# A change to a kernel

A Trainium2 kernel in Tile for eight cores. Each change is traced through the code before it is run; then its result is given, and at the end why.

## The reference

~~~python
import jax, jax.numpy as jnp
from jax import lax
import numpy as np
D_MODEL = 1024
BATCH = 1
SEQ = 1024
DEPTH = 1
SB_HEADS = 8
SB_HEAD_DIM = 64
SB_WIDTH = SB_HEADS * SB_HEAD_DIM
Q_BLOCK = 128
CONV_GROUPS = 8
CONV_GROUP_DIM = 64
CONV_WIDTH = CONV_GROUPS * CONV_GROUP_DIM
CONV_KSIZE = 3
N_BRANCHES = 2
N_GROUPS = 4
EXPERTS_PER_GROUP = 8
N_EXPERTS = N_GROUPS * EXPERTS_PER_GROUP
TOP_K_IN_GROUP = 2
D_EXPERT = 256
NORM_EPS = 1e-6
IN_SIZES = (SB_WIDTH, SB_WIDTH, SB_WIDTH, CONV_WIDTH, CONV_WIDTH, CONV_WIDTH, D_MODEL, D_MODEL)
IN_PROJ_WIDTH = sum(IN_SIZES)
IN_SPLITS = tuple(int(s) for s in np.cumsum(IN_SIZES)[:-1])
kernel_name = "hybrid_stickbreak_shortconv_hmoe"
def rms_norm(x, g):
    xf = x.astype(jnp.float32)
    y = xf * lax.rsqrt(jnp.mean(xf * xf, axis=-1, keepdims=True) + NORM_EPS)
    return (y * g.astype(jnp.float32)).astype(x.dtype)
def stick_breaking_attention(q, k, v):
    B, H, S, dh = q.shape
    n_blocks = S // Q_BLOCK
    scale = SB_HEAD_DIM ** -0.5
    kf = k.astype(jnp.float32)
    vf = v.astype(jnp.float32)
    key_pos = jnp.arange(S)
    def one_block(i):
        start = i * Q_BLOCK
        qb = lax.dynamic_slice_in_dim(q, start, Q_BLOCK, axis=2).astype(jnp.float32)
        z = jnp.einsum('bhqd,bhkd->bhqk', qb, kf) * scale
        q_pos = start + jnp.arange(Q_BLOCK)
        mask = key_pos[None, :] < q_pos[:, None]
        neg_log_1m_beta = jnp.where(mask, jax.nn.softplus(z), 0.0)
        tail = lax.cumsum(neg_log_1m_beta, axis=3, reverse=True) - neg_log_1m_beta
        a = jnp.where(mask, jnp.exp(jax.nn.log_sigmoid(z) - tail), 0.0)
        return jnp.einsum('bhqk,bhkd->bhqd', a, vf)
    out = lax.map(one_block, jnp.arange(n_blocks))
    out = jnp.transpose(out, (1, 0, 3, 2, 4)).reshape(B, S, H * dh)
    return out.astype(q.dtype)
def short_conv_mixer(b_gate, c_gate, u, conv_w):
    S = u.shape[1]
    cu = c_gate * u
    cu_pad = jnp.pad(cu, ((0, 0), (CONV_KSIZE - 1, 0), (0, 0)))
    y = conv_w[0] * cu_pad[:, 0:S]
    for j in range(1, CONV_KSIZE):
        y = y + conv_w[j] * cu_pad[:, j:j + S]
    return b_gate * y
def hierarchical_moe(h, w_rg, b_rg, w_re, b_re, w_gate, w_up, w_down):
    N = h.shape[0]
    hf = h.astype(jnp.float32)
    g_logits = hf @ w_rg.astype(jnp.float32) + b_rg.astype(jnp.float32)
    g_prob = jax.nn.softmax(g_logits, axis=-1)
    _, g_idx = lax.top_k(g_logits, 1)
    g_w = jnp.take_along_axis(g_prob, g_idx, axis=-1)
    e_logits = (hf @ w_re.astype(jnp.float32) + b_re.astype(jnp.float32)).reshape(N, N_GROUPS, EXPERTS_PER_GROUP)
    e_in_group = jnp.take_along_axis(e_logits, g_idx[:, :, None], axis=1)[:, 0]
    top_v, top_i = lax.top_k(e_in_group, TOP_K_IN_GROUP)
    top_w = jax.nn.softmax(top_v, axis=-1)
    within = jnp.sum(jax.nn.one_hot(top_i, EXPERTS_PER_GROUP, dtype=jnp.float32) * top_w[..., None], axis=1)
    combine = (jax.nn.one_hot(g_idx[:, 0], N_GROUPS, dtype=jnp.float32)[:, :, None]
               * within[:, None, :] * g_w[:, :, None]).astype(h.dtype)
    y = jnp.zeros_like(h)
    for g in range(N_GROUPS):
        sl = slice(g * EXPERTS_PER_GROUP, (g + 1) * EXPERTS_PER_GROUP)
        act = jax.nn.silu(jnp.einsum('nd,edf->nef', h, w_gate[sl])) * jnp.einsum('nd,edf->nef', h, w_up[sl])
        act = act * combine[:, g, :, None]
        y = y + jnp.einsum('nef,efd->nd', act, w_down[sl])
    return y
def setup_float32(seed: int = 0) -> dict:
    key = jax.random.key(0)
    ks = jax.random.split(key, 20)
    f32 = jnp.float32
    nrm = lambda k, shape, fan_in: jax.random.normal(k, shape, f32) * (fan_in ** -0.5)
    gain = lambda k, shape: 1.0 + 0.05 * jax.random.normal(k, shape, f32)
    return {
        "x": jax.random.normal(ks[0], (BATCH, SEQ, D_MODEL), f32),
        "norm_mix_g": gain(ks[1], (DEPTH, D_MODEL)),
        "w_in": nrm(ks[2], (DEPTH, D_MODEL, IN_PROJ_WIDTH), D_MODEL),
        "q_norm_g": gain(ks[3], (DEPTH, SB_HEAD_DIM)),
        "k_norm_g": gain(ks[4], (DEPTH, SB_HEAD_DIM)),
        "conv_w": nrm(ks[5], (DEPTH, CONV_KSIZE, CONV_WIDTH), CONV_KSIZE),
        "w_sb_branch": nrm(ks[6], (DEPTH, SB_WIDTH, D_MODEL), SB_WIDTH),
        "w_conv_branch": nrm(ks[7], (DEPTH, CONV_WIDTH, D_MODEL), CONV_WIDTH),
        "w_out": nrm(ks[8], (DEPTH, D_MODEL, D_MODEL), D_MODEL),
        "norm_ffn_g": gain(ks[9], (DEPTH, D_MODEL)),
        "w_router_group": nrm(ks[10], (DEPTH, D_MODEL, N_GROUPS), D_MODEL),
        "b_router_group": 0.01 * jax.random.normal(ks[11], (DEPTH, N_GROUPS), f32),
        "w_router_expert": nrm(ks[12], (DEPTH, D_MODEL, N_EXPERTS), D_MODEL),
        "b_router_expert": 0.01 * jax.random.normal(ks[13], (DEPTH, N_EXPERTS), f32),
        "w_gate_e": nrm(ks[14], (DEPTH, N_EXPERTS, D_MODEL, D_EXPERT), D_MODEL),
        "w_up_e": nrm(ks[15], (DEPTH, N_EXPERTS, D_MODEL, D_EXPERT), D_MODEL),
        "w_down_e": nrm(ks[16], (DEPTH, N_EXPERTS, D_EXPERT, D_MODEL), D_EXPERT),
    }
def reference_float32(x, norm_mix_g, w_in, q_norm_g, k_norm_g, conv_w, w_sb_branch, w_conv_branch,
              w_out, norm_ffn_g, w_router_group, b_router_group, w_router_expert,
              b_router_expert, w_gate_e, w_up_e, w_down_e):
    B, S, D = x.shape
    for l in range(DEPTH):
        h = rms_norm(x, norm_mix_g[l])
        proj = h @ w_in[l]
        q, k, v, c_b, c_c, c_u, g_a, g_b = jnp.split(proj, IN_SPLITS, axis=-1)
        q = rms_norm(q.reshape(B, S, SB_HEADS, SB_HEAD_DIM), q_norm_g[l]).transpose(0, 2, 1, 3)
        k = rms_norm(k.reshape(B, S, SB_HEADS, SB_HEAD_DIM), k_norm_g[l]).transpose(0, 2, 1, 3)
        v = v.reshape(B, S, SB_HEADS, SB_HEAD_DIM).transpose(0, 2, 1, 3)
        branch_a = stick_breaking_attention(q, k, v) @ w_sb_branch[l]
        branch_b = short_conv_mixer(c_b, c_c, c_u, conv_w[l]) @ w_conv_branch[l]
        merged = jax.nn.sigmoid(g_a) * branch_a + jax.nn.sigmoid(g_b) * branch_b
        x = x + merged @ w_out[l]
        h2 = rms_norm(x, norm_ffn_g[l]).reshape(B * S, D)
        y = hierarchical_moe(h2, w_router_group[l], b_router_group[l], w_router_expert[l],
                             b_router_expert[l], w_gate_e[l], w_up_e[l], w_down_e[l])
        x = x + y.reshape(B, S, D)
    return x
_drawn_inputs = setup_float32
def setup_float32(seed=0):
    import zlib
    import numpy as np
    out = dict(_drawn_inputs(seed))
    spreads = {}
    factors = {'q_norm_g': 2.741, 'k_norm_g': 3.267, 'b_router_group': 4.12, 'b_router_expert': 3.675}
    for name, (base, spread) in spreads.items():
        noise = np.random.default_rng([zlib.crc32(name.encode()), seed]).standard_normal(out[name].shape)
        drawn = base * np.exp(spread * noise) if base else spread * noise
        out[name] = __import__('jax').numpy.asarray(drawn.astype(out[name].dtype))
    for name, factor in factors.items():
        out[name] = (out[name] * factor).astype(out[name].dtype)
    return out
def setup_inputs():
    return {k: jnp.asarray(v).astype(jnp.bfloat16) for k, v in setup_float32(0).items()}
def reference(**inputs):
    out = reference_float32(**{k: v.astype(jnp.float32) for k, v in inputs.items()})
    return jax.tree.map(lambda v: v.astype(jnp.bfloat16), out)
~~~

## The kernel

This version passes the check below.

~~~python
import numpy as np
import ml_dtypes
from concourse import mybir
import concourse.bass as bass
BF = mybir.dt.bfloat16
F32 = mybir.dt.float32
U32 = mybir.dt.uint32
ACT = mybir.ActivationFunctionType
ALU = mybir.AluOpType
AX = mybir.AxisListType
GROUPS = [list(range(8))]
C = 24
HC = C // 2
NE = 4
EC = NE * C
EPS = 1e-6
BIG = 1e30
def input_shard_spec():
    cores = ("core_a", "core_b", "hbm")
    return {
        "w_gate_e": (None, cores, None, None),
        "w_up_e": (None, cores, None, None),
        "w_down_e": (None, cores, None, None),
    }
def _consts():
    i = np.arange(128)
    ident = np.eye(128)
    maskneg = np.where(i[None, :] < i[:, None], 0.0, -BIG)
    s1 = (i[None, :] == i[:, None] + 1) * 1.0
    s2 = (i[None, :] == i[:, None] + 2) * 1.0
    c1 = (i[None, :] + 128 == i[:, None] + 1) * 1.0
    c2 = (i[None, :] + 128 == i[:, None] + 2) * 1.0
    upper = (i[:, None] < i[None, :]) * 1.0
    iota32 = np.broadcast_to(np.arange(32)[None, :], (128, 32))
    iotac = np.broadcast_to(np.arange(1, C + 1)[None, :], (128, C))
    t = np.concatenate([ident, maskneg, s1, s2, c1, c2, upper, iota32, iotac], axis=1)
    return np.ascontiguousarray(t.astype(ml_dtypes.bfloat16))
def kernel(tc, ins, outs):
    nc = tc.nc
    out = outs[0]
    x_d = ins["x"][0]
    w_in = ins["w_in"][0]
    pid = nc.sync.partition_id()
    with tc.sbuf_pool(name="per", bufs=1) as per, tc.sbuf_pool(name="wk", bufs=2) as wk:
        pha_cm = tc.sbuf_pool(name="pha", bufs=1)
        pha = pha_cm.__enter__()
        wka_cm = tc.sbuf_pool(name="wka", bufs=2)
        wka = wka_cm.__enter__()
        cst_np = _consts()
        cst_d = nc.inline_tensor(cst_np, name="cst_tab")
        cst = per.tile([128, cst_np.shape[1]], BF, name="cst")
        nc.scalar.dma_start(out=cst[:], in_=cst_d[:, :])
        ident = cst[:, 0:128]
        maskneg = cst[:, 128:256]
        sh = [ident, cst[:, 256:384], cst[:, 384:512]]
        ca = [None, cst[:, 512:640], cst[:, 640:768]]
        upper = cst[:, 768:896]
        iota32 = cst[:, 896:928]
        iotac = cst[:, 928:928 + C]
        idf = per.tile([128, 128], F32, name="idf")
        nc.gpsimd.tensor_copy(idf[:], ident)
        nhalf = per.tile([128, 16], F32, name="nhalf")
        nc.gpsimd.memset(nhalf[:], -0.5)
        x_sb = pha.tile([128, 8, 1024], BF, name="x_sb")
        w1 = pha.tile([128, 8, 6, 64], BF, name="w1")
        w2 = pha.tile([128, 8, 2, 128], BF, name="w2")
        gm = per.tile([128, 8], BF, name="gm")
        for t in range(2):
            nc.sync.dma_start(out=x_sb[:, t, :], in_=x_d[t * 128:(t + 1) * 128, :])
        nc.scalar.dma_start(out=gm[:], in_=ins["norm_mix_g"][0].rearrange("(k p) -> p k", p=128))
        w1v = w_in[:, 0:3072].rearrange("(k p) (j c) -> p k j c", p=128, c=512)
        for k in range(8):
            nc.sync.dma_start(out=w1[:, k, :, :], in_=w1v[:, k, :, bass.ds(pid * 64, 64)])
        for t in range(2, 8):
            nc.sync.dma_start(out=x_sb[:, t, :], in_=x_d[t * 128:(t + 1) * 128, :])
        gq = per.tile([64, 2], BF, name="gq")
        nc.scalar.dma_start(out=gq[:, 0:1], in_=ins["q_norm_g"].rearrange("o d -> d o"))
        nc.scalar.dma_start(out=gq[:, 1:2], in_=ins["k_norm_g"].rearrange("o d -> d o"))
        cw = pha.tile([128, 3, 64], BF, name="cw")
        nc.sync.dma_start(
            out=cw[:],
            in_=ins["conv_w"][0][:, bass.ds(pid * 64, 64)].unsqueeze(0).to_broadcast([128, 3, 64]),
        )
        w2v = w_in[:, 3072:5120].rearrange("(k p) (j c) -> p k j c", p=128, c=1024)
        for j in range(2):
            nc.sync.dma_start(out=w2[:, :, j, :], in_=w2v[:, :, j, bass.ds(pid * 128, 128)])
        xo = per.tile([128, 1024], BF, name="xo")
        nc.sync.dma_start(out=xo[:], in_=x_d[bass.ds(pid * 128, 128), :])
        wbr = per.tile([128, 8, 1024], BF, name="wbr")
        nc.sync.dma_start(out=wbr[0:64, :, :], in_=ins["w_sb_branch"][0].rearrange("(h p) n -> p h n", p=64))
        nc.sync.dma_start(out=wbr[64:128, :, :], in_=ins["w_conv_branch"][0].rearrange("(h p) n -> p h n", p=64))
        wo = per.tile([128, 8, 1024], BF, name="wo")
        nc.sync.dma_start(out=wo[:], in_=ins["w_out"][0].rearrange("(k p) n -> p k n", p=128))
        wr = per.tile([128, 8, 36], BF, name="wr")
        nc.sync.dma_start(out=wr[:, :, 0:4], in_=ins["w_router_group"][0].rearrange("(k p) n -> p k n", p=128))
        nc.sync.dma_start(out=wr[:, :, 4:36], in_=ins["w_router_expert"][0].rearrange("(k p) n -> p k n", p=128))
        g2 = per.tile([128, 8], BF, name="g2")
        nc.sync.dma_start(out=g2[:], in_=ins["norm_ffn_g"][0].rearrange("(k p) -> p k", p=128))
        br = per.tile([128, 36], BF, name="br")
        nc.sync.dma_start(out=br[:, 0:4], in_=ins["b_router_group"][:, :].to_broadcast([128, 4]))
        nc.sync.dma_start(out=br[:, 4:36], in_=ins["b_router_expert"][:, :].to_broadcast([128, 32]))
        wg = per.tile([128, NE, 8, 256], BF, name="wg")
        wu = per.tile([128, NE, 8, 256], BF, name="wu")
        wd = per.tile([128, NE, 2, 1024], BF, name="wd")
        for e in range(NE):
            nc.sync.dma_start(out=wg[:, e], in_=ins["w_gate_e"][0, e].rearrange("(k p) f -> p k f", p=128))
            nc.sync.dma_start(out=wu[:, e], in_=ins["w_up_e"][0, e].rearrange("(k p) f -> p k f", p=128))
            nc.sync.dma_start(out=wd[:, e], in_=ins["w_down_e"][0, e].rearrange("(k p) n -> p k n", p=128))
        gmf = per.tile([128, 8], F32, name="gmf")
        nc.vector.tensor_copy(gmf[:], gm[:])
        gqf = per.tile([64, 2], F32, name="gqf")
        nc.vector.tensor_copy(gqf[:], gq[:])
        gqk = per.tile([64, 1], F32, name="gqk")
        nc.vector.tensor_scalar(gqk[:], gqf[:, 0:1], gqf[:, 1:2], 0.125, ALU.mult, ALU.mult)
        for k in range(8):
            nc.vector.tensor_scalar(w1[:, k], w1[:, k], gmf[:, k:k + 1], None, ALU.mult)
        ssx = per.tile([128, 8], F32, name="ssx")
        rx = per.tile([128, 8], F32, name="rx")
        xT = pha.tile([128, 8, 8, 128], BF, name="xT")
        pj = pha.tile([128, 8, 6, 64], BF, name="pj")
        qn = pha.tile([128, 8, 2, 64], BF, name="qn")
        qT = pha.tile([64, 1024], BF, name="qT")
        kT = pha.tile([64, 1024], BF, name="kT")
        sg = per.tile([128, 8, 256], BF, name="sg")
        so = per.tile([128, 8, 128], BF, name="so")
        gt = per.tile([128, 8, 256], BF, name="gt")
        ro = per.tile([128, 8, 128], BF, name="ro")
        x1 = per.tile([128, 1024], F32, name="x1")
        with tc.psum_pool(name="psz", bufs=2) as psz, tc.psum_pool(name="psm", bufs=2) as psm, \
                tc.psum_pool(name="pst", bufs=2) as pst:
            for t in range(8):
                junk = wka.tile([128, 1024], BF, name="junk")
                nc.scalar.activation(junk[:], x_sb[:, t, :], ACT.Square, accum_out=ssx[:, t:t + 1])
                nc.vector.tensor_scalar(rx[:, t:t + 1], ssx[:, t:t + 1], 1.0 / 1024, EPS, ALU.mult, ALU.add)
                nc.gpsimd.tensor_tensor(rx[:, t:t + 1], rx[:, t:t + 1], nhalf[:, 0:1], ALU.pow)
                pt = pst.tile([128, 8, 128], BF, name="pt")
                for k in range(8):
                    nc.tensor.transpose(pt[:, k, :], x_sb[:, t, k * 128:(k + 1) * 128], ident)
                nc.vector.tensor_copy(xT[:, t], pt[:])
                pp = psm.tile([128, 512], F32, name="pp")
                for k in range(8):
                    nc.tensor.matmul(pp[:, 0:384], xT[:, t, k, :], w1[:, k].rearrange("p j c -> p (j c)"),
                                     start=(k == 0), stop=(k == 7))
                nc.scalar.mul(pj[:, t].rearrange("p j c -> p (j c)"), pp[:, 0:384], rx[:, t:t + 1])
                sq = wka.tile([128, 2, 64], F32, name="sq")
                nc.gpsimd.tensor_tensor(sq[:], pj[:, t, 0:2, :], pj[:, t, 0:2, :], ALU.mult)
                sn = wka.tile([128, 2], F32, name="sn")
                nc.vector.tensor_reduce(sn[:], sq[:], AX.X, ALU.add)
                nc.vector.tensor_scalar(sn[:], sn[:], 1.0 / 64, EPS, ALU.mult, ALU.add)
                nc.gpsimd.tensor_tensor(sn[:], sn[:], nhalf[:, 0:2], ALU.pow)
                for j in range(2):
                    nc.vector.tensor_scalar(qn[:, t, j, :], pj[:, t, j, :], sn[:, j:j + 1], None, ALU.mult)
                pq = pst.tile([128, 8, 128], BF, name="pt")
                for j in range(2):
                    nc.tensor.transpose(pq[0:64, j, :], qn[:, t, j, :], ident)
                nc.scalar.mul(qT[:, t * 128:(t + 1) * 128], pq[0:64, 0, :], gqk[:, 0:1])
                nc.vector.tensor_copy(kT[:, t * 128:(t + 1) * 128], pq[0:64, 1, :])
                L = (t + 1) * 128
                zp = psz.tile([128, 1024], F32, name="zp")
                for n0 in range(0, L, 512):
                    n1 = min(L, n0 + 512)
                    last = n1 == L
                    nc.tensor.matmul(zp[:, n0:n1], qT[:, t * 128:L], kT[:, n0:n1], start=True, stop=not last)
                    if last:
                        nc.tensor.matmul(zp[:, L - 128:L], ident, maskneg, start=False, stop=True)
                omb = wka.tile([128, 1025], F32, name="omb")
                nc.gpsimd.memset(omb[:, L:L + 1], 1.0)
                nc.scalar.activation(omb[:, 0:L], zp[:, 0:L], ACT.Sigmoid, scale=-1.0)
                beta = wka.tile([128, 1024], BF, name="beta")
                nc.scalar.activation(beta[:, 0:L], zp[:, 0:L], ACT.Sigmoid)
                cex = wka.tile([128, 1024], BF, name="cex")
                nc.vector.tensor_tensor_scan(cex[:, 0:L][:, ::-1], omb[:, 1:L + 1][:, ::-1],
                                             omb[:, 1:L + 1][:, ::-1], 1.0, ALU.mult, ALU.bypass)
                am = wka.tile([128, 1024], BF, name="am")
                nc.vector.tensor_tensor(am[:, 0:L], beta[:, 0:L], cex[:, 0:L], ALU.mult)
                pa = pst.tile([128, 8, 128], BF, name="pt")
                for j in range(t + 1):
                    nc.tensor.transpose(pa[:, j, :], am[:, j * 128:(j + 1) * 128], ident)
                aT = wka.tile([128, 8, 128], BF, name="aT")
                nc.vector.tensor_copy(aT[:, 0:t + 1], pa[:, 0:t + 1])
                po = psm.tile([128, 512], F32, name="pp")
                for j in range(t + 1):
                    nc.tensor.matmul(po[0:64, 0:128], pj[:, j, 2, :], aT[:, j, :], start=(j == 0), stop=(j == t))
                nc.scalar.copy(so[0:64, t, :], po[0:64, 0:128])
            for j in range(2):
                for k in range(8):
                    nc.vector.tensor_scalar(w2[:, k, j, :], w2[:, k, j, :], gmf[:, k:k + 1], None, ALU.mult)
            for t in range(8):
                pp = psm.tile([128, 512], F32, name="pp")
                for k in range(8):
                    nc.tensor.matmul(pp[:, 0:256], xT[:, t, k, :], w2[:, k].rearrange("p j c -> p (j c)"),
                                     start=(k == 0), stop=(k == 7))
                nc.scalar.activation(sg[:, t, :], pp[:, 0:256], ACT.Sigmoid, scale=rx[:, t:t + 1])
            cu = pha.tile([128, 8, 64], BF, name="cu")
            nc.gpsimd.tensor_tensor(cu[:], pj[:, :, 4, :], pj[:, :, 5, :], ALU.mult)
            cws = pha.tile([128, 3, 8, 64], BF, name="cws")
            for j in range(3):
                nc.gpsimd.tensor_tensor(cws[:, j], cu[:], cw[:, j:j + 1, :].to_broadcast([128, 8, 64]), ALU.mult)
            py = psm.tile([128, 512], F32, name="pp")
            pyv = py[:].rearrange("p (t c) -> p t c", t=8)
            for s in range(3):
                nc.tensor.matmul(pyv, sh[s], cws[:, 2 - s], start=(s == 0), stop=False)
            for s in (1, 2):
                nc.tensor.matmul(pyv[:, 1:8, :], ca[s], cws[:, 2 - s, 0:7, :], start=False, stop=(s == 2))
            yb = pha.tile([128, 8, 64], BF, name="yb")
            nc.vector.tensor_tensor(yb[:], pyv, pj[:, :, 3, :], ALU.mult)
            pyt = pst.tile([128, 8, 128], BF, name="pt")
            for t in range(8):
                nc.tensor.transpose(pyt[64:128, t, :], yb[:, t, :], ident)
            nc.vector.tensor_copy(so[64:128], pyt[64:128])
        with tc.collective(replica_groups=GROUPS, shared_outs=[gt[:], ro[:]], sems=2) as cc:
            s0, s1 = cc.sems
            i0 = cc.remote_dma_broadcast_einops(gt[:], sg[:], remote_sem=s0, rearrange="R p S f -> S p R f")
            i1 = cc.remote_dma_broadcast_einops(ro[:], so[:], remote_sem=s1, rearrange="R p S f -> S p R f")
            cc.wait_inc(s0, i0, acquire=[gt[:]])
            cc.wait_inc(s1, i1, acquire=[ro[:]])
        wka_cm.__exit__(None, None, None)
        pha_cm.__exit__(None, None, None)
        phb_cm = tc.sbuf_pool(name="phb", bufs=1, reuse_waits="tile")
        phb = phb_cm.__enter__()
        g2f = per.tile([128, 8], F32, name="g2f")
        nc.vector.tensor_copy(g2f[:], g2[:])
        wrf = per.tile([128, 8, 36], F32, name="wrf")
        nc.gpsimd.tensor_tensor(wrf[:], wr[:], g2f[:].unsqueeze(2).to_broadcast([128, 8, 36]), ALU.mult)
        ss2 = per.tile([128, 2], F32, name="ss2")
        x1s = phb.tile([128, 1024], BF, name="x1s")
        x1T = phb.tile([128, 8, 128], F32, name="x1T")
        lg = per.tile([128, 40], F32, name="lg")
        with tc.psum_pool(name="psa", bufs=1) as psa, tc.psum_pool(name="psb", bufs=2) as psb:
            mg = phb.tile([128, 1024], BF, name="mg")
            pA = psa.tile([128, 1024], F32, name="pA")
            pB = psa.tile([128, 1024], F32, name="pB")
            for n in range(2):
                ns = slice(n * 512, (n + 1) * 512)
                for h in range(8):
                    nc.tensor.matmul(pA[:, ns], ro[0:64, h, :], wbr[0:64, h, ns], start=(h == 0), stop=(h == 7))
                    nc.tensor.matmul(pB[:, ns], ro[64:128, h, :], wbr[64:128, h, ns], start=(h == 0), stop=(h == 7))
                ma = wk.tile([128, 512], BF, name="ma")
                mb = wk.tile([128, 512], BF, name="mb")
                gv = gt[:, 4 * n:4 * n + 4, :].rearrange("p r (j c) -> p r j c", j=2)
                nc.vector.tensor_tensor(ma[:].rearrange("p (r c) -> p r c", r=4),
                                        pA[:, ns].rearrange("p (r c) -> p r c", r=4), gv[:, :, 0, :], ALU.mult)
                nc.vector.tensor_tensor(mb[:].rearrange("p (r c) -> p r c", r=4),
                                        pB[:, ns].rearrange("p (r c) -> p r c", r=4), gv[:, :, 1, :], ALU.mult)
                nc.vector.tensor_tensor(mg[:, ns], ma[:], mb[:], ALU.add)
            pm = psb.tile([128, 8, 128], BF, name="pm")
            mT = phb.tile([128, 8, 128], BF, name="mT")
            for k in range(8):
                nc.tensor.transpose(pm[:, k, :], mg[:, k * 128:(k + 1) * 128], ident)
            nc.scalar.copy(mT[:, 0:4], pm[:, 0:4])
            nc.vector.tensor_copy(mT[:, 4:8], pm[:, 4:8])
            for n in range(2):
                ns = slice(n * 512, (n + 1) * 512)
                px = psb.tile([128, 512], F32, name="px")
                for k in range(8):
                    nc.tensor.matmul(px[:], mT[:, k, :], wo[:, k, ns], start=(k == 0), stop=(k == 7))
                nc.vector.tensor_tensor(x1[:, ns], px[:], xo[:, ns], ALU.add)
                junk2 = wk.tile([128, 512], BF, name="junk2")
                nc.scalar.activation(junk2[:], x1[:, ns], ACT.Square, accum_out=ss2[:, n:n + 1])
            r2 = per.tile([128, 1], F32, name="r2")
            nc.vector.tensor_tensor(r2[:], ss2[:, 0:1], ss2[:, 1:2], ALU.add)
            nc.vector.tensor_scalar(r2[:], r2[:], 1.0 / 1024, EPS, ALU.mult, ALU.add)
            nc.gpsimd.tensor_tensor(r2[:], r2[:], nhalf[:, 0:1], ALU.pow)
            for n in range(2):
                p1 = psa.tile([128, 1024], F32, name="pA" if n == 0 else "pB")
                for k in range(4):
                    nc.tensor.transpose(p1[:, k * 128:(k + 1) * 128], x1[:, (4 * n + k) * 128:(4 * n + k + 1) * 128], idf[:])
                if n == 0:
                    nc.scalar.copy(x1T[:, 0:4], p1[:, 0:512].rearrange("p (k c) -> p k c", k=4))
                else:
                    nc.vector.tensor_copy(x1T[:, 4:8], p1[:, 0:512].rearrange("p (k c) -> p k c", k=4))
            pl = psb.tile([128, 512], F32, name="px")
            for k in range(8):
                nc.tensor.matmul(pl[:, 0:36], x1T[:, k, :], wrf[:, k, :], start=(k == 0), stop=(k == 7))
            nc.scalar.mul(x1s[:], x1[:], r2[:, 0:1])
            nc.vector.memset(lg[:, 4:8], -BIG)
            nc.vector.scalar_tensor_tensor(lg[:, 0:4], pl[:, 0:4], r2[:, 0:1], br[:, 0:4], ALU.mult, ALU.add)
            nc.vector.scalar_tensor_tensor(lg[:, 8:40], pl[:, 4:36], r2[:, 0:1], br[:, 4:36], ALU.mult, ALU.add)
        gmx = per.tile([128, 8], F32, name="gmx")
        gix = per.tile([128, 8], U32, name="gix")
        nc.vector.max(gmx[:], lg[:, 0:8])
        nc.vector.max_index(gix[:], gmx[:], lg[:, 0:8])
        gif = per.tile([128, 1], F32, name="gif")
        nc.vector.tensor_copy(gif[:], gix[:, 0:1])
        pen = per.tile([128, 4], F32, name="pen")
        nc.vector.tensor_scalar(pen[:], iota32[:, 0:4], gif[:, 0:1], -BIG, ALU.not_equal, ALU.mult)
        em = per.tile([128, 4, 8], F32, name="em")
        nc.vector.tensor_tensor(em[:], lg[:, 8:40].rearrange("p (g e) -> p g e", g=4),
                                pen[:].unsqueeze(2).to_broadcast([128, 4, 8]), ALU.add)
        emv = em[:].rearrange("p g e -> p (g e)")
        emx = per.tile([128, 8], F32, name="emx")
        eix = per.tile([128, 8], U32, name="eix")
        nc.vector.max(emx[:], emv)
        nc.vector.max_index(eix[:], emx[:], emv)
        eif = per.tile([128, 2], F32, name="eif")
        nc.vector.tensor_copy(eif[:], eix[:, 0:2])
        M1 = per.tile([128, 32], BF, name="M1")
        M2 = per.tile([128, 32], BF, name="M2")
        MM = per.tile([128, 32], BF, name="MM")
        nc.vector.tensor_scalar(M1[:], iota32, eif[:, 0:1], None, ALU.is_equal)
        nc.vector.tensor_scalar(M2[:], iota32, eif[:, 1:2], None, ALU.is_equal)
        nc.vector.tensor_tensor(MM[:], M1[:], M2[:], ALU.add)
        gd = per.tile([128, 4], F32, name="gd")
        nc.vector.tensor_scalar(gd[:], lg[:, 0:4], gmx[:, 0:1], None, ALU.subtract)
        nc.scalar.activation(gd[:], gd[:], ACT.Sigmoid, scale=-1.0)
        nc.vector.reciprocal(gd[:], gd[:])
        gw = per.tile([128, 1], F32, name="gw")
        nc.vector.tensor_reduce(gw[:], gd[:], AX.X, ALU.add)
        nc.vector.tensor_scalar(gw[:], gw[:], -4.0, None, ALU.add)
        nc.vector.reciprocal(gw[:], gw[:])
        ed = per.tile([128, 2], F32, name="ed")
        nc.vector.tensor_tensor(ed[:, 0:1], emx[:, 0:1], emx[:, 1:2], ALU.subtract)
        nc.vector.tensor_tensor(ed[:, 1:2], emx[:, 1:2], emx[:, 0:1], ALU.subtract)
        nc.scalar.activation(ed[:], ed[:], ACT.Sigmoid)
        nc.vector.tensor_scalar(ed[:], ed[:], gw[:, 0:1], None, ALU.mult)
        We = per.tile([128, 32], F32, name="We")
        nc.vector.tensor_scalar(We[:], M1[:], ed[:, 0:1], None, ALU.mult)
        nc.vector.scalar_tensor_tensor(We[:], M2[:], ed[:, 1:2], We[:], ALU.mult, ALU.add)
        P = phb.tile([128, 32, C], BF, name="P")
        Pw = phb.tile([128, 32, C], BF, name="Pw")
        CT = phb.tile([EC, 8, 128], BF, name="CT")
        sd = [phb.tile([128, 8, 4, EC], BF, name=f"sd{i}") for i in range(2)]
        rd = [phb.tile([128, 8, 4, EC], BF, name=f"rd{i}") for i in range(2)]
        with tc.psum_pool(name="psd", bufs=2) as psd, tc.psum_pool(name="psp", bufs=2) as psp:
            pc = psp.tile([128, 512], F32, name="pc")
            nc.tensor.matmul(pc[:, 0:32], upper, MM[:], start=True, stop=True)
            posm = per.tile([128, 32], BF, name="posm")
            nc.vector.scalar_tensor_tensor(posm[:], pc[:, 0:32], 1.0, MM[:], ALU.add, ALU.mult)
            nc.vector.tensor_tensor(P[:], iotac.unsqueeze(1).to_broadcast([128, 32, C]),
                                    posm[:].unsqueeze(2).to_broadcast([128, 32, C]), ALU.is_equal)
            Pf = P[:].rearrange("p e s -> p (e s)")
            for k in range(8):
                pd = psd.tile([128, 1024], F32, name="pd")
                NS = 32 * C
                nc.tensor.matmul(pd[:, 0:512], x1s[:, k * 128:(k + 1) * 128], Pf[:, 0:512], start=True, stop=True)
                nc.tensor.matmul(pd[:, 512:NS], x1s[:, k * 128:(k + 1) * 128], Pf[:, 512:NS], start=True, stop=True)
                dst = sd[k // 4][:, :, k % 4, :]
                srcv = pd[:, 0:NS].rearrange("p (r f) -> p r f", r=8)
                if k % 2 == 0:
                    nc.scalar.mul(dst, srcv, g2f[:, k:k + 1])
                else:
                    nc.vector.tensor_scalar(dst, srcv, g2f[:, k:k + 1], None, ALU.mult)
            with tc.collective(replica_groups=GROUPS, shared_outs=[rd[0][:], rd[1][:]], sems=2) as cc:
                incs = []
                for i in range(2):
                    incs.append(cc.remote_dma_broadcast_einops(
                        rd[i][:].rearrange("p r k f -> p r (k f)"), sd[i][:].rearrange("p r k f -> p r (k f)"),
                        remote_sem=cc.sems[i], rearrange="R p S f -> S p R f"))
                for i in range(2):
                    cc.wait_inc(cc.sems[i], incs[i], acquire=[rd[i][:]])
            nc.gpsimd.tensor_tensor(Pw[:], P[:], We[:].unsqueeze(2).to_broadcast([128, 32, C]), ALU.mult)
            Pwf = Pw[:].rearrange("p e s -> p (e s)")
            pct = psp.tile([128, 8, 128], BF, name="pct")
            for r in range(8):
                nc.tensor.transpose(pct[0:EC, r, :], Pwf[:, r * EC:(r + 1) * EC], ident)
            nc.vector.tensor_copy(CT[:], pct[0:EC])
        Y = phb.tile([8 * HC, 8, 1024], BF, name="Y")
        rY = phb.tile([8 * HC, 8, 1024], BF, name="rY")
        NT = 8 * C
        with tc.psum_pool(name="psg", bufs=2) as psg, tc.psum_pool(name="psy", bufs=2) as psy:
            for e in range(NE):
                pg = psg.tile([128, 2, NT], F32, name="pg")
                pu = psg.tile([128, 2, NT], F32, name="pu")
                for (pz, wz) in ((pg, wg), (pu, wu)):
                    for ft in range(2):
                        for k in range(8):
                            rhs = rd[k // 4][:, :, k % 4, e * C:(e + 1) * C].rearrange("p r (b a) -> p b r a", b=2)
                            nc.tensor.matmul(pz[:, ft, :].rearrange("p (b r a) -> p b r a", b=2, r=8),
                                             wz[:, e, k, ft * 128:(ft + 1) * 128], rhs,
                                             start=(k == 0), stop=(k == 7))
                sgm = wk.tile([128, 2, NT], F32, name="sgm")
                nc.scalar.activation(sgm[:], pg[:], ACT.Sigmoid)
                nc.vector.tensor_tensor(sgm[:], sgm[:], pg[:], ALU.mult)
                av = wk.tile([128, 2, NT], BF, name="av")
                nc.vector.tensor_tensor(av[:], sgm[:], pu[:], ALU.mult)
                for b in range(2):
                    py2 = psy.tile([128, 1024], F32, name="py2")
                    for n in range(2):
                        for ft in range(2):
                            nc.tensor.matmul(py2[0:8 * HC, n * 512:(n + 1) * 512],
                                             av[:, ft, b * 8 * HC:(b + 1) * 8 * HC],
                                             wd[:, e, ft, n * 512:(n + 1) * 512], start=(ft == 0), stop=(ft == 1))
                    nc.scalar.copy(Y[:, 2 * e + b, 0:512], py2[0:8 * HC, 0:512])
                    nc.vector.tensor_copy(Y[:, 2 * e + b, 512:1024], py2[0:8 * HC, 512:1024])
            with tc.collective(replica_groups=GROUPS, shared_outs=[rY[:]], sems=1) as cc:
                inc = cc.remote_dma_broadcast_einops(rY[:], Y[:], remote_sem=cc.sems[0],
                                                     rearrange="R (S a) b n -> S (b a) R n", sizes={"a": HC})
                cc.wait_inc(cc.sems[0], inc, acquire=[rY[:]])
        fin = phb.tile([128, 1024], BF, name="fin")
        ev = phb.tile([128, 8, 1024], BF, name="ev")
        with tc.psum_pool(name="psf", bufs=2) as psf:
            for n in range(2):
                ns = slice(n * 512, (n + 1) * 512)
                pf = psf.tile([128, 512], F32, name="pf")
                for r in range(8):
                    nc.tensor.matmul(pf[:], CT[:, r, :], rY[:, r, ns], start=(r == 0), stop=(r == 7))
                nc.vector.tensor_tensor(fin[:, ns], pf[:], x1[:, ns], ALU.add)
        with tc.collective(replica_groups=GROUPS, shared_outs=[ev[:]], sems=1) as cc:
            inc = cc.remote_dma_broadcast_einops(ev[:], fin[:], remote_sem=cc.sems[0], repeat="R p f -> S p R f")
            cc.wait_inc(cc.sems[0], inc, acquire=[ev[:]])
        nc.sync.dma_start(out=out[0].rearrange("(r p) f -> p r f", p=128), in_=ev[:])
        phb_cm.__exit__(None, None, None)
~~~

## The check

Each version is built for the chip and then run in the instruction-level simulator with its race detector on. The run must end, and the outputs must be finite and agree with the reference within bounds. A version can fail by a data race, a semaphore race, a deadlock, NaN or inf, wrong values, a read of memory that it has not written, or a refusal by the build. The simulator fills memory that was never written with NaN and refuses most reads of bytes that still belong to an earlier tile. Tile gives a tile its slot at its first write; tiles of one tag take their slots in the order in which the code first writes them, while other ready work may be reordered; a deadlock over slots is found when the kernel is built. The race detector takes semaphore waits and drains, with what follows from them, as order. Queue order serves between TensorE's matmuls and transposes, except in the row-tile case below; on another engine it does not order a compute instruction's write after an earlier compute instruction's read, whatever the distance. It also counts as data races, when nothing orders them, two engines on one PSUM bank and 32-partition quadrant, reads included; two matmuls from different row tiles of one tiling mode into one bank and quadrant; and two Pool instructions in which different Q7 cores both read or both write the same 16 partitions, the cores being counted from each operand's start partition. A wait on an engine's compute instruction covers its earlier compute instructions. Most reads of SBUF or PSUM bytes last written under another tensor's name are refused, padding included.

## Change 1, to the kernel above

~~~diff
--- before.py
+++ after.py
@@ -62,28 +62,30 @@
         nhalf = per.tile([128, 16], F32, name="nhalf")
         nc.gpsimd.memset(nhalf[:], -0.5)
         x_sb = pha.tile([128, 8, 1024], BF, name="x_sb")
-        w1 = pha.tile([128, 8, 6, 64], BF, name="w1")
-        w2 = pha.tile([128, 8, 2, 128], BF, name="w2")
+        wq = pha.tile([128, 8, 3, 64], BF, name="wq")
+        w2 = pha.tile([128, 8, 448], BF, name="w2")
         gm = per.tile([128, 8], BF, name="gm")
-        for t in range(2):
-            nc.sync.dma_start(out=x_sb[:, t, :], in_=x_d[t * 128:(t + 1) * 128, :])
+        nc.sync.dma_start(out=x_sb[:, 0, :], in_=x_d[0:128, :])
         nc.scalar.dma_start(out=gm[:], in_=ins["norm_mix_g"][0].rearrange("(k p) -> p k", p=128))
-        w1v = w_in[:, 0:3072].rearrange("(k p) (j c) -> p k j c", p=128, c=512)
-        for k in range(8):
-            nc.sync.dma_start(out=w1[:, k, :, :], in_=w1v[:, k, :, bass.ds(pid * 64, 64)])
-        for t in range(2, 8):
+        for j in range(3):
+            nc.sync.dma_start(out=wq[:, :, j, :],
+                              in_=w_in[:, bass.ds(pid * 64 + 512 * j, 64)].rearrange("(k p) c -> p k c", p=128))
+        for t in range(1, 8):
             nc.sync.dma_start(out=x_sb[:, t, :], in_=x_d[t * 128:(t + 1) * 128, :])
         gq = per.tile([64, 2], BF, name="gq")
         nc.scalar.dma_start(out=gq[:, 0:1], in_=ins["q_norm_g"].rearrange("o d -> d o"))
         nc.scalar.dma_start(out=gq[:, 1:2], in_=ins["k_norm_g"].rearrange("o d -> d o"))
+        for j in range(3):
+            nc.sync.dma_start(out=w2[:, :, j * 64:(j + 1) * 64],
+                              in_=w_in[:, bass.ds(pid * 64 + 1536 + 512 * j, 64)].rearrange("(k p) c -> p k c", p=128))
+        for j in range(2):
+            nc.sync.dma_start(out=w2[:, :, 192 + j * 128:192 + (j + 1) * 128],
+                              in_=w_in[:, bass.ds(pid * 128 + 3072 + 1024 * j, 128)].rearrange("(k p) c -> p k c", p=128))
         cw = pha.tile([128, 3, 64], BF, name="cw")
         nc.sync.dma_start(
             out=cw[:],
             in_=ins["conv_w"][0][:, bass.ds(pid * 64, 64)].unsqueeze(0).to_broadcast([128, 3, 64]),
         )
-        w2v = w_in[:, 3072:5120].rearrange("(k p) (j c) -> p k j c", p=128, c=1024)
-        for j in range(2):
-            nc.sync.dma_start(out=w2[:, :, j, :], in_=w2v[:, :, j, bass.ds(pid * 128, 128)])
         xo = per.tile([128, 1024], BF, name="xo")
         nc.sync.dma_start(out=xo[:], in_=x_d[bass.ds(pid * 128, 128), :])
         wbr = per.tile([128, 8, 1024], BF, name="wbr")
@@ -109,15 +111,13 @@
         gmf = per.tile([128, 8], F32, name="gmf")
         nc.vector.tensor_copy(gmf[:], gm[:])
         gqf = per.tile([64, 2], F32, name="gqf")
-        nc.vector.tensor_copy(gqf[:], gq[:])
         gqk = per.tile([64, 1], F32, name="gqk")
-        nc.vector.tensor_scalar(gqk[:], gqf[:, 0:1], gqf[:, 1:2], 0.125, ALU.mult, ALU.mult)
-        for k in range(8):
-            nc.vector.tensor_scalar(w1[:, k], w1[:, k], gmf[:, k:k + 1], None, ALU.mult)
         ssx = per.tile([128, 8], F32, name="ssx")
+        ms = per.tile([128, 8], F32, name="ms")
         rx = per.tile([128, 8], F32, name="rx")
         xT = pha.tile([128, 8, 8, 128], BF, name="xT")
-        pj = pha.tile([128, 8, 6, 64], BF, name="pj")
+        vv = pha.tile([128, 8, 64], BF, name="vv")
+        pj = pha.tile([128, 8, 3, 64], BF, name="pj")
         qn = pha.tile([128, 8, 2, 64], BF, name="qn")
         qT = pha.tile([64, 1024], BF, name="qT")
         kT = pha.tile([64, 1024], BF, name="kT")
@@ -126,85 +126,128 @@
         gt = per.tile([128, 8, 256], BF, name="gt")
         ro = per.tile([128, 8, 128], BF, name="ro")
         x1 = per.tile([128, 1024], F32, name="x1")
-        with tc.psum_pool(name="psz", bufs=2) as psz, tc.psum_pool(name="psm", bufs=2) as psm, \
-                tc.psum_pool(name="pst", bufs=2) as pst:
-            for t in range(8):
+        with tc.psum_pool(name="pst", bufs=2) as pst, tc.psum_pool(name="psq", bufs=1) as psq, \
+                tc.psum_pool(name="psz", bufs=2) as psz, tc.psum_pool(name="psg0", bufs=1) as psg0, \
+                tc.psum_pool(name="pso", bufs=1) as pso, tc.psum_pool(name="psn", bufs=1) as psn:
+            qp = {}
+            ams = {}
+            def stage_t(t):
                 junk = wka.tile([128, 1024], BF, name="junk")
                 nc.scalar.activation(junk[:], x_sb[:, t, :], ACT.Square, accum_out=ssx[:, t:t + 1])
-                nc.vector.tensor_scalar(rx[:, t:t + 1], ssx[:, t:t + 1], 1.0 / 1024, EPS, ALU.mult, ALU.add)
-                nc.gpsimd.tensor_tensor(rx[:, t:t + 1], rx[:, t:t + 1], nhalf[:, 0:1], ALU.pow)
                 pt = pst.tile([128, 8, 128], BF, name="pt")
                 for k in range(8):
                     nc.tensor.transpose(pt[:, k, :], x_sb[:, t, k * 128:(k + 1) * 128], ident)
-                nc.vector.tensor_copy(xT[:, t], pt[:])
-                pp = psm.tile([128, 512], F32, name="pp")
+                nc.vector.tensor_copy(xT[:, t, 0:5], pt[:, 0:5])
+                nc.scalar.copy(xT[:, t, 5:8], pt[:, 5:8])
+                if t % 2 == 1:
+                    ts = slice(t - 1, t + 1)
+                    nc.vector.tensor_scalar(ms[:, ts], ssx[:, ts], 1.0 / 1024, EPS, ALU.mult, ALU.add)
+                    nc.gpsimd.tensor_tensor(rx[:, ts], ms[:, ts], nhalf[:, 0:2], ALU.pow)
+            def stage_q(t):
+                if t % 2 == 0:
+                    qp[t // 2] = psq.tile([128, 2, 192], F32, name="qp")
+                pp = qp[t // 2]
                 for k in range(8):
-                    nc.tensor.matmul(pp[:, 0:384], xT[:, t, k, :], w1[:, k].rearrange("p j c -> p (j c)"),
+                    nc.tensor.matmul(pp[:, t % 2, :], xT[:, t, k, :], wq[:, k].rearrange("p j c -> p (j c)"),
                                      start=(k == 0), stop=(k == 7))
-                nc.scalar.mul(pj[:, t].rearrange("p j c -> p (j c)"), pp[:, 0:384], rx[:, t:t + 1])
-                sq = wka.tile([128, 2, 64], F32, name="sq")
-                nc.gpsimd.tensor_tensor(sq[:], pj[:, t, 0:2, :], pj[:, t, 0:2, :], ALU.mult)
-                sn = wka.tile([128, 2], F32, name="sn")
+            def stage_n(u):
+                pp = qp[u]
+                ts = slice(2 * u, 2 * u + 2)
+                qk = wka.tile([128, 2, 2, 64], F32, name="qk")
+                qkv = qk[:].rearrange("p t j c -> p t (j c)")
+                nc.scalar.copy(qkv, pp[:, :, 0:128])
+                for i in range(2):
+                    nc.scalar.mul(vv[:, 2 * u + i, :], pp[:, i, 128:192], rx[:, 2 * u + i:2 * u + i + 1])
+                sq = wka.tile([128, 2, 2, 64], F32, name="sq")
+                nc.gpsimd.tensor_tensor(sq[:], qk[:], qk[:], ALU.mult)
+                sn = wka.tile([128, 2, 2], F32, name="sn")
                 nc.vector.tensor_reduce(sn[:], sq[:], AX.X, ALU.add)
-                nc.vector.tensor_scalar(sn[:], sn[:], 1.0 / 64, EPS, ALU.mult, ALU.add)
-                nc.gpsimd.tensor_tensor(sn[:], sn[:], nhalf[:, 0:2], ALU.pow)
-                for j in range(2):
-                    nc.vector.tensor_scalar(qn[:, t, j, :], pj[:, t, j, :], sn[:, j:j + 1], None, ALU.mult)
-                pq = pst.tile([128, 8, 128], BF, name="pt")
-                for j in range(2):
-                    nc.tensor.transpose(pq[0:64, j, :], qn[:, t, j, :], ident)
-                nc.scalar.mul(qT[:, t * 128:(t + 1) * 128], pq[0:64, 0, :], gqk[:, 0:1])
-                nc.vector.tensor_copy(kT[:, t * 128:(t + 1) * 128], pq[0:64, 1, :])
+                em_ = wka.tile([128, 2], F32, name="em_")
+                nc.vector.tensor_scalar(em_[:], ms[:, ts], 64.0 * EPS, None, ALU.mult)
+                nc.vector.tensor_tensor(sn[:], sn[:], em_[:].unsqueeze(2).to_broadcast([128, 2, 2]), ALU.add)
+                nc.gpsimd.tensor_tensor(sn[:], sn[:], nhalf[:, 0:4].rearrange("p (a b) -> p a b", a=2), ALU.pow)
+                nc.vector.tensor_tensor(qn[:, ts], qk[:], sn[:].unsqueeze(3).to_broadcast([128, 2, 2, 64]), ALU.mult)
+                pq = psn.tile([64, 2, 2, 128], BF, name="pq")
+                for i in range(2):
+                    for j in range(2):
+                        nc.tensor.transpose(pq[:, j, i, :], qn[:, 2 * u + i, j, :], ident)
+                cs = slice(u * 256, (u + 1) * 256)
+                nc.scalar.mul(qT[:, cs], pq[:, 0].rearrange("p i c -> p (i c)"), gqk[:, 0:1])
+                nc.vector.tensor_copy(kT[:, cs], pq[:, 1].rearrange("p i c -> p (i c)"))
+            def stage_z(t):
                 L = (t + 1) * 128
-                zp = psz.tile([128, 1024], F32, name="zp")
+                omb = wka.tile([128, 1024], F32, name="omb")
                 for n0 in range(0, L, 512):
                     n1 = min(L, n0 + 512)
                     last = n1 == L
-                    nc.tensor.matmul(zp[:, n0:n1], qT[:, t * 128:L], kT[:, n0:n1], start=True, stop=not last)
+                    zp = psz.tile([128, 512], F32, name="zp")
+                    nc.tensor.matmul(zp[:, 0:n1 - n0], qT[:, t * 128:L], kT[:, n0:n1], start=True, stop=not last)
                     if last:
-                        nc.tensor.matmul(zp[:, L - 128:L], ident, maskneg, start=False, stop=True)
-                omb = wka.tile([128, 1025], F32, name="omb")
-                nc.gpsimd.memset(omb[:, L:L + 1], 1.0)
-                nc.scalar.activation(omb[:, 0:L], zp[:, 0:L], ACT.Sigmoid, scale=-1.0)
-                beta = wka.tile([128, 1024], BF, name="beta")
-                nc.scalar.activation(beta[:, 0:L], zp[:, 0:L], ACT.Sigmoid)
-                cex = wka.tile([128, 1024], BF, name="cex")
-                nc.vector.tensor_tensor_scan(cex[:, 0:L][:, ::-1], omb[:, 1:L + 1][:, ::-1],
-                                             omb[:, 1:L + 1][:, ::-1], 1.0, ALU.mult, ALU.bypass)
+                        nc.tensor.matmul(zp[:, L - 128 - n0:L - n0], ident, maskneg, start=False, stop=True)
+                    nc.scalar.activation(omb[:, n0:n1], zp[:, 0:n1 - n0], ACT.Sigmoid, scale=-1.0)
+                cum = wka.tile([128, 1025], F32, name="cum")
+                nc.gpsimd.memset(cum[:, L:L + 1], 1.0)
+                nc.vector.tensor_tensor_scan(cum[:, 0:L][:, ::-1], omb[:, 0:L][:, ::-1],
+                                             omb[:, 0:L][:, ::-1], 1.0, ALU.mult, ALU.bypass)
                 am = wka.tile([128, 1024], BF, name="am")
-                nc.vector.tensor_tensor(am[:, 0:L], beta[:, 0:L], cex[:, 0:L], ALU.mult)
+                nc.gpsimd.tensor_tensor(am[:, 0:L], cum[:, 1:L + 1], cum[:, 0:L], ALU.subtract)
+                ams[t] = am
+            def stage_v(t):
+                am = ams[t]
                 pa = pst.tile([128, 8, 128], BF, name="pt")
                 for j in range(t + 1):
                     nc.tensor.transpose(pa[:, j, :], am[:, j * 128:(j + 1) * 128], ident)
                 aT = wka.tile([128, 8, 128], BF, name="aT")
-                nc.vector.tensor_copy(aT[:, 0:t + 1], pa[:, 0:t + 1])
-                po = psm.tile([128, 512], F32, name="pp")
+                h = (t + 1) // 2
+                nc.vector.tensor_copy(aT[:, 0:t + 1 - h], pa[:, 0:t + 1 - h])
+                if h:
+                    nc.scalar.copy(aT[:, t + 1 - h:t + 1], pa[:, t + 1 - h:t + 1])
+                po = pso.tile([64, 128], F32, name="po")
                 for j in range(t + 1):
-                    nc.tensor.matmul(po[0:64, 0:128], pj[:, j, 2, :], aT[:, j, :], start=(j == 0), stop=(j == t))
-                nc.scalar.copy(so[0:64, t, :], po[0:64, 0:128])
-            for j in range(2):
+                    nc.tensor.matmul(po[:], vv[:, j, :], aT[:, j, :], start=(j == 0), stop=(j == t))
+                nc.scalar.copy(so[0:64, t, :], po[:])
+            def stage_f(t):
+                pp = psg0.tile([128, 448], F32, name="pg0")
                 for k in range(8):
-                    nc.vector.tensor_scalar(w2[:, k, j, :], w2[:, k, j, :], gmf[:, k:k + 1], None, ALU.mult)
-            for t in range(8):
-                pp = psm.tile([128, 512], F32, name="pp")
-                for k in range(8):
-                    nc.tensor.matmul(pp[:, 0:256], xT[:, t, k, :], w2[:, k].rearrange("p j c -> p (j c)"),
-                                     start=(k == 0), stop=(k == 7))
-                nc.scalar.activation(sg[:, t, :], pp[:, 0:256], ACT.Sigmoid, scale=rx[:, t:t + 1])
+                    nc.tensor.matmul(pp[:], xT[:, t, k, :], w2[:, k, :], start=(k == 0), stop=(k == 7))
+                nc.vector.tensor_scalar(pj[:, t].rearrange("p j c -> p (j c)"), pp[:, 0:192], rx[:, t:t + 1],
+                                        None, ALU.mult)
+                nc.scalar.activation(sg[:, t, :], pp[:, 192:448], ACT.Sigmoid, scale=rx[:, t:t + 1])
+            for st in range(15):
+                if st == 1:
+                    for k in range(8):
+                        nc.vector.tensor_scalar(wq[:, k], wq[:, k], gmf[:, k:k + 1], None, ALU.mult)
+                    nc.vector.tensor_copy(gqf[:], gq[:])
+                    nc.vector.tensor_scalar(gqk[:], gqf[:, 0:1], gqf[:, 1:2], 0.125, ALU.mult, ALU.mult)
+                if st < 8:
+                    stage_t(st)
+                if 0 <= st - 1 < 8:
+                    stage_q(st - 1)
+                if st - 2 in (1, 3, 5, 7):
+                    stage_n((st - 2) // 2)
+                if st == 4:
+                    for k in range(8):
+                        nc.vector.tensor_scalar(w2[:, k], w2[:, k], gmf[:, k:k + 1], None, ALU.mult)
+                if 0 <= st - 4 < 8:
+                    stage_z(st - 4)
+                if 0 <= st - 6 < 8:
+                    stage_v(st - 6)
+                if 0 <= st - 5 < 8:
+                    stage_f(st - 5)
             cu = pha.tile([128, 8, 64], BF, name="cu")
-            nc.gpsimd.tensor_tensor(cu[:], pj[:, :, 4, :], pj[:, :, 5, :], ALU.mult)
+            nc.vector.tensor_tensor(cu[:], pj[:, :, 1, :], pj[:, :, 2, :], ALU.mult)
             cws = pha.tile([128, 3, 8, 64], BF, name="cws")
             for j in range(3):
-                nc.gpsimd.tensor_tensor(cws[:, j], cu[:], cw[:, j:j + 1, :].to_broadcast([128, 8, 64]), ALU.mult)
-            py = psm.tile([128, 512], F32, name="pp")
+                nc.vector.tensor_tensor(cws[:, j], cu[:], cw[:, j:j + 1, :].to_broadcast([128, 8, 64]), ALU.mult)
+            py = psg0.tile([128, 512], F32, name="pg0")
             pyv = py[:].rearrange("p (t c) -> p t c", t=8)
             for s in range(3):
                 nc.tensor.matmul(pyv, sh[s], cws[:, 2 - s], start=(s == 0), stop=False)
             for s in (1, 2):
                 nc.tensor.matmul(pyv[:, 1:8, :], ca[s], cws[:, 2 - s, 0:7, :], start=False, stop=(s == 2))
             yb = pha.tile([128, 8, 64], BF, name="yb")
-            nc.vector.tensor_tensor(yb[:], pyv, pj[:, :, 3, :], ALU.mult)
-            pyt = pst.tile([128, 8, 128], BF, name="pt")
+            nc.vector.tensor_tensor(yb[:], pyv, pj[:, :, 0, :], ALU.mult)
+            pyt = psn.tile([128, 8, 128], BF, name="pq")
             for t in range(8):
                 nc.tensor.transpose(pyt[64:128, t, :], yb[:, t, :], ident)
             nc.vector.tensor_copy(so[64:128], pyt[64:128])
~~~

### Trace

1. Hunks in order.
   - Loads: `w1` becomes `wq` [128,8,3,64] and `w2` becomes [128,8,448]; their DMAs are cut per column block.
   - Setup: the `gqf`, `gqk` and `wq` scalings move into the stage loop. `ms`, `vv` and a smaller `pj` [128,8,3,64] appear.
   - PSUM: pools become pst(2), psq(1), psz(2), psg0(1), pso(1), psn(1).
   - Body: the t loop is cut into stage_t, q, n, z, v, f over `st` 0..14. The q/k norm is rewritten on raw sums. `beta` and `cex` give way to `cum` with a difference.
   - Tail: the conv mixer reads `pj` 0..2, its products move to Vector, `py` uses tag pg0 and `pyt` uses tag pq.

2. Weight columns. `bass.ds(pid * 64 + 512 * j, 64)` for j=0..2 gives q, k, v of the core's head. `pid * 64 + 1536 + 512 * j` gives c_b, c_c, c_u at 1536, 2048, 2560. `pid * 128 + 3072 + 1024 * j` gives both gates. In `w2` they occupy 0..191 and 192..447, all 448 columns. The conv reads index 0 as b and 1 and 2 as c and u, which agrees.

3. PSUM space. pt is 8*128*2 = 2048 B, two banks. qp is 2*192*4 = 1536 B, one. zp is 2048 B, two. pg0 is at most 2048 B, one. po is one, and pq is at most 2048 B, one. The total is 8 banks of 8. SBUF: `w1`+`w2`+`pj` were 16384 B and `wq`+`w2`+`pj`+`vv` are 3072+7168+3072+1024 = 14336 B. In wka, `cum` (4100 B) replaces `beta` and `cex` (4096 B), and `qk` and a larger `sq` add under 2 KiB per buffer. Growth is small.

4. Two groups in one qp bank. stage_q(0) runs start at k=0 to stop at k=7 on columns 0..191, then stage_q(1) starts on 192..383. Does the second start destroy the first? The Trainium skill's PSUM page says it clears written-bits over the bank, not data, and the first group is already finished by then. The data stays intact.

5. Slot of qp. At st=3 `stage_q(2)` makes a new qp with bufs=1, ahead of `stage_n(0)`, which still reads the old one. Does this lock? The new tile gets its slot at its first write, which needs the readers in stage_n(0): the `qk` copy and the two `vv` muls. Those need stage_q(0), stage_q(1) and `rx` from stage_t(1), none of which needs the new qp. Ready work may move ahead, so no cycle follows.

6. Slots of am, pt and pq. At st=6 `stage_z(2)` makes a third `am` (bufs 2) before `stage_v(0)` reads the first. stage_v(0) needs a pt slot after stage_t(6)'s, which frees by its two copies, and needs am(0), which needs n(0). Neither needs am(2). In the last trips, v(7) at st=13 needs z(7) from st=11, which needs n(3) from st=9. For t=4, `zp` is made twice, 512 columns then 128, each freed by its sigmoid into `omb`. No cycle appears.

7. Banks shared by engines. `pt[:, 0:5]` is read by Vector and `pt[:, 5:8]` by Scalar, and `pp` in stage_f is read likewise. Each is one tile, and Tile orders pairs of engines on a bank within one tensor. The row tile of every new matmul starts at partition 0 over all 128 rows, so no mixed row tiles arise. This closes.

8. Written before read. `cum[:, L:L+1]` is set by memset and 0..L-1 by the scan; `am` reads 0..L. `omb` is written over 0..L in the n0 loop. `wq` is scaled at st=1 ahead of stage_q(0), and `w2` at st=4 ahead of stage_f(0) at st=5. `ms` pairs are ready by stage_t(2u+1) before stage_n(u). `pyt` is written and read only on partitions 64..127. The new GpSimd operands are all in SBUF and start at partition 0.

9. Difference of products. `cum[i]` is the product over j>=i of 1-beta_j, so `cum[i+1] - cum[i]` = beta_i times the product over j>i. That is the reference's weight. Masked keys have omb = 1 and give 0. Both operands are float32, so cancellation costs only about 1e-7.

10. The q/k norm. The reference needs raw q times (S/64 + eps*ms)^-0.5, where S is the sum of squares of the raw projection and `rx` = ms^-0.5. The code takes `sn` = S by `tensor_reduce`, adds `em_` = 64*EPS*ms, and raises to -0.5. That is (64*(S/64 + eps*ms))^-0.5, one eighth of the wanted factor. Is the eight restored anywhere?
    - `qn` is `qk` times `sn`, with no constant.
    - `kT` is a plain copy.
    - `qT` takes `gqk`, whose constant is still `0.125` in the moved line. That is the attention scale 64^-0.5, which the earlier code already used with a full norm.
    - The zp matmul and both uses of it take scale -1 only.
    The eight is lost on q and again on k, so z is 1/64 of its value.

11. Size of the effect. With gains near 2.741 and 3.267 the true z has spread about 2.741*3.267*8*0.125, roughly 9. The new z has roughly 0.14. Every beta then sits near 0.5 and the weights fall as 1/2, 1/4, 1/8 over the last keys, whatever the content, where the true weights are almost one key. The mask still holds, since -1e30 is added after. `so` carries this through `wbr` and `wo` into `x1`, then into routing and experts. All of it stays finite.

12. Weighing. The schedule, slot, bank and coverage checks met no fault. The normalisation loss is certain on every schedule and touches every token with at least one visible key. The forecast is a run that ends with finite outputs off from the reference, the attention scores being 64 times too small.

Verdict before the run: it gives wrong values (chance of passing: 4 in 100).

### Result

The version gave wrong values.

~~~text
AssertionError: relative error 3.238180e-01 > 2e-2
assert 0.32381800835508995 < 0.02
~~~

## Trying a fix

Step 10 found it: the relative error 3.238180e-01 against the bound 2e-2 comes from `sn` lacking an eight on q and on k. The repair must supply 64 once; `gqk` reaches every score, so its constant 0.125 becomes 8.0.

~~~diff
--- before.py
+++ after.py
@@ -219,5 +219,5 @@
                         nc.vector.tensor_scalar(wq[:, k], wq[:, k], gmf[:, k:k + 1], None, ALU.mult)
                     nc.vector.tensor_copy(gqf[:], gq[:])
-                    nc.vector.tensor_scalar(gqk[:], gqf[:, 0:1], gqf[:, 1:2], 0.125, ALU.mult, ALU.mult)
+                    nc.vector.tensor_scalar(gqk[:], gqf[:, 0:1], gqf[:, 1:2], 8.0, ALU.mult, ALU.mult)
                 if st < 8:
                     stage_t(st)
~~~

The scores become 8.0/64 = 0.125 times the dot product of the normalised q and k, with the gains, as in the reference. The factor is a power of two, so rounding to bfloat16 in `qn`, `qT` and `kT` is unchanged in relative terms. No instruction, tile or wait is added. What remains is that sharper scores expose the float32 difference of `cum` values, whose absolute error stays near 1e-7, far below the bound. Chance of passing: 93 in 100.

The patched version passed the check.

The pass confirms that the one constant accounts for the wrong values and that the rest of the change meets the check as a whole; the patched version was not run on a chip. The patch cures the fault and gives up nothing of the change: no order, tile or instruction is added. The other hunks were tested only together. Another place to mend would be `sn`, scaled by 8 before `qn`, at the cost of added work.

## Why change 1 failed

The deciding rule is arithmetic in the reference: `rms_norm` divides by the root of the mean of squares, and a plain sum over 64 columns makes that root 8 times larger. Before the change `1.0 / 64, EPS` formed the mean, so `0.125` in `gqk` had only the attention scale to supply. A chip would compute the same wrong scores.

The trace in hindsight. Step 10 decided the case, and its factor of 64 is exactly the ratio between the repair's `8.0` and `0.125`.

Two statements are false. Step 7 says of every new matmul "over all 128 rows"; `qT` and `kT` have 64 partitions, so the score matmul spans 64 rows. Step 10 says "both uses of it"; with `beta` gone, each `zp` tile has one use, the sigmoid with `scale=-1.0`. Neither alters the finding.

The patched version passes with this one line changed, so the slot, bank and coverage doubts of steps 3 to 8 are settled for this check.

To carry over. When a norm is rewritten from a mean of squares to a plain sum, carry the root of the count through each normalised operand and check that a later constant restores it; here q and k each lose 8, and the score loses 64.
